# A change to a kernel

A Trainium2 kernel in Tile for eight cores. Each change is traced through the code before it is run; then its result is given, and at the end why.

## The inputs

From the reference program:

~~~python
D_MODEL = 1024
BATCH = 1
SEQ = 2048
DEPTH = 2
CHUNK = 64
N_META = 16
EPS = 1e-6
N_EVEN = (DEPTH + 1) // 2
N_ODD = DEPTH // 2
CONV_W = 4
LRU_WIDTH = D_MODEL
LRU_BLOCKS = 4
LRU_BLOCK = LRU_WIDTH // LRU_BLOCKS
RG_LRU_C = 8.0
SSD_WIDTH = D_MODEL
SSD_HEAD_DIM = 64
SSD_HEADS = SSD_WIDTH // SSD_HEAD_DIM
SSD_GROUPS = 2
SSD_HPG = SSD_HEADS // SSD_GROUPS
SSD_STATE = 128
SSD_CHUNK = CHUNK
SSD_CONV_DIM = SSD_WIDTH + 2 * SSD_GROUPS * SSD_STATE
EVEN_SPLITS = (LRU_WIDTH, 2 * LRU_WIDTH, 2 * LRU_WIDTH + SSD_WIDTH,
               2 * LRU_WIDTH + SSD_WIDTH + SSD_CONV_DIM)
EVEN_IN = 2 * LRU_WIDTH + SSD_WIDTH + SSD_CONV_DIM + SSD_HEADS
EVEN_MIX = LRU_WIDTH + SSD_WIDTH
SB_HEADS = 16
SB_HEAD_DIM = D_MODEL // SB_HEADS
SB_WIDTH = SB_HEADS * SB_HEAD_DIM
SB_BLOCK = 128
ODD_IN = 4 * SB_WIDTH
kernel_name = 'hybrid_rglru_ssd_stickbreaking_meta'
~~~

The reference program's inputs, by name, type and shape, before any split over the cores:

~~~text
x: bfloat16 [1, 2048, 1024]
meta: bfloat16 [16, 1024]
even_norm: bfloat16 [1, 1024]
even_w_in: bfloat16 [1, 1024, 4624]
lru_conv_w: bfloat16 [1, 4, 1024]
lru_conv_b: bfloat16 [1, 1024]
lru_w_a: bfloat16 [1, 4, 256, 256]
lru_b_a: bfloat16 [1, 1024]
lru_w_x: bfloat16 [1, 4, 256, 256]
lru_b_x: bfloat16 [1, 1024]
lru_lambda: bfloat16 [1, 1024]
ssd_conv_w: bfloat16 [1, 4, 1536]
ssd_conv_b: bfloat16 [1, 1536]
ssd_dt_bias: bfloat16 [1, 16]
ssd_a_log: bfloat16 [1, 16]
ssd_d: bfloat16 [1, 16]
ssd_norm: bfloat16 [1, 1024]
even_w_out: bfloat16 [1, 2048, 1024]
odd_norm: bfloat16 [1, 1024]
odd_w_in: bfloat16 [1, 1024, 4096]
odd_w_out: bfloat16 [1, 1024, 1024]
final_norm: bfloat16 [1024]
~~~

## The kernel

This version passes the check below. Parts that the changes do not touch are left out, as marked.

~~~python
from concourse import mybir
import concourse.bass as bass
from concourse.libnrt import ArmIdentity
from concourse.kernels.custom_comms.operand import get_peer_info
BF = mybir.dt.bfloat16
F32 = mybir.dt.float32
AF = mybir.ActivationFunctionType
ALU = mybir.AluOpType
GROUP = [list(range(8))]
L = 272
TT = [(0, 128), (128, 128), (256, 16)]
NWARM = 16
# ... lines 13 to 18 left out
def arm_route(arm):
    me = arm.logical % 8
    base = arm.logical - me
    if me:
        return me, (CORE[base], get_peer_info(arm.pa, CORE[base]).peer_dma_mask)
    return 0, sum(bin(get_peer_info(CORE[base + r], arm.pa).peer_dma_mask).count("1") for r in range(1, 8))
def bc(ap, shape):
    return ap.to_broadcast(shape)
def kernel(tc, ins, outs):
    nc = tc.nc
    out = outs[0]
    V, S, G, T = nc.vector, nc.scalar, nc.gpsimd, nc.tensor
    from contextlib import ExitStack
    with ExitStack() as es:
# ... lines 33 to 40 stand in the diff
        pid_v = nc.vector.partition_id()
        def psj():
            return pj.tile([128, 512], F32, name="psj")
        def psx():
            return px.tile([128, 512], F32, name="psx")
        def pst():
            return pt.tile([128, 1024], BF, name="pst")
        x = ins["x"][0]
        ET = mybir.EngineType
        xt = [keep_p.tile([128, 1024], BF, name=f"xt{i}") for i in range(3)]
        fnb = cp.tile([128, 1024], BF, name="fnb")
        metat = fnb[0:16, :]
        w1 = ins["even_w_in"][0].rearrange("(k p) n -> p k n", p=128)
        wdt = cp.tile([128, 8, 16], BF, name="wdt")
        rowsA = cp.tile([80, 128], BF, name="rowsA")
        rowsB = cp.tile([68, 128], BF, name="rowsB")
        hrow = cp.tile([1, 48], BF, name="hrow")
        wga = cp.tile([128, 8, 256], BF, name="wga")
        wgx = cp.tile([128, 8, 256], BF, name="wgx")
# ... lines 60 to 76 left out
        rl(nc.sync, rowsA[32:40, :], ins["lru_conv_b"][0])
        wc1 = {}
        for c in (8, 6, 7, 0, 1):
            wc1[c] = wchunk(w1[:, :, c * 512:c * 512 + 512])
        nc.sync.dma_start(out=wga[:], in_=ins["lru_w_a"][0].rearrange("b (k p) j -> p (b k) j", p=128))
        nc.sync.dma_start(out=wgx[:], in_=ins["lru_w_x"][0].rearrange("b (k p) j -> p (b k) j", p=128))
        for c in (4, 5, 2, 3):
            wc1[c] = wchunk(w1[:, :, c * 512:c * 512 + 512])
        def w1col(c, k):
            return wc1[c // 4][:, k, (c % 4) * 128:(c % 4) * 128 + 128]
        ident = cp.tile([128, 128], BF, name="ident")
        identf = cp.tile([128, 128], F32, name="identf")
        onesf = cp.tile([128, 128], F32, name="onesf")
        trif = cp.tile([128, 128], F32, name="trif")
# ... lines 91 to 96 stand in the diff
        selb = cp.tile([96, 16, 128], BF, name="selb")
        epst = cp.tile([128, 1], F32, name="epst")
        pws = cp.tile([128, 8], F32, name="pws")
        ftab = cp.tile([128, 8], F32, name="ftab")
        flag = cp.tile([128, 1], F32, name="flag")
        nflag = cp.tile([128, 1], F32, name="nflag")
        LCW, LCB, BA, BX, LAM, SN, ON, SCW, SCB, EN = 0, 32, 40, 48, 56, 64, 72, 80, 128, 140
        prm = cp.tile([128, 160], F32, name="prm")
        def col(b, i):
            return prm[:, b + i:b + i + 1]
        hb = cp.tile([128, 16], F32, name="hb")
        c2 = cp.tile([128, 8], F32, name="c2")
        c2n = cp.tile([128, 8], F32, name="c2n")
        tmp8 = cp.tile([128, 8], F32, name="tmp8")
        hb48 = cp.tile([128, 48], F32, name="hb48")
        nega = cp.tile([128, 16], F32, name="nega")
        dcol = cp.tile([128, 8], F32, name="dcol")
        h1 = keep_p.tile([128, 8, L], BF, name="h1")
# ... lines 115 to 117 left out
        with tc.sbuf_pool(name="l1", bufs=1) as l1, tc.sbuf_pool(name="l1r", bufs=2) as l1r, tc.sbuf_pool(name="l1d", bufs=3) as l1d, tc.manual_schedule(engines={ET.Activation, ET.PE, ET.DVE, ET.Pool}):
# ... lines 119 to 125 left out
            V.memset(selb[:], 0.0)
            V.memset(onesf[:], 1.0)
            V.memset(epst[:], EPS)
            V.memset(onesb[:], 1.0)
# ... lines 130 to 134 left out
            S.activation(tmp8[:, 0:1], epst[:], AF.Exp)
            wsrc = selb[:, 0:4, :].rearrange("p h c -> p (h c)")
            def warm(n):
                w = pst()[:].bitcast(F32)
                for _ in range(n):
                    T.matmul(w, selb[:, 0, :], wsrc, start=True, stop=True)
            warm(NWARM)
            G.affine_select(out=identf[:], in_=onesf[:], pattern=[[-1, 128]], compare_op=ALU.is_equal, fill=0.0, base=0, channel_multiplier=1)
# ... lines 143 to 148 left out
            for q in range(3):
                G.affine_select(out=sel[:], in_=sel[:], pattern=[[-1, 16]], compare_op=ALU.not_equal, fill=1.0, base=-32 * q, channel_multiplier=1)
            V.tensor_copy(flag[:], ftab[:, bass.ds(pid_v, 1)])
            V.tensor_copy(ident[:], identf[:])
            V.tensor_scalar(nflag[:], flag[:], -1.0, 1.0, ALU.mult, ALU.add)
            for i in range(2):
                S.activation(mtf[:, i * 1024:i * 1024 + 1024], xt[i][:, :], AF.Square, scale=1.0 / 32, accum_out=ss[:, i:i + 1])
            V.tensor_scalar(xt[2][0:16, :], xt[2][0:16, :], nflag[0:16, :], None, ALU.mult)
            V.tensor_scalar(metat, metat, flag[0:16, :], None, ALU.mult)
            V.tensor_tensor(xt[2][0:16, :], xt[2][0:16, :], metat, ALU.add)
            S.activation(mtf[0:16, 2048:3072], xt[2][0:16, :], AF.Square, scale=1.0 / 32, accum_out=ss[0:16, 2:3])
            V.tensor_scalar(ss[:, 0:2], ss[:, 0:2], EPS, None, ALU.add)
            G.tensor_tensor(ss[:, 0:2], ss[:, 0:2], pws[:, 0:2], ALU.pow)
            for i in range(2):
                V.tensor_scalar(us[i], xt[i][:], ss[:, i:i + 1], None, ALU.mult)
            V.tensor_scalar(ss[0:16, 2:3], ss[0:16, 2:3], EPS, None, ALU.add)
            G.tensor_tensor(ss[0:16, 2:3], ss[0:16, 2:3], pws[0:16, 0:1], ALU.pow)
            V.tensor_scalar(us[2][0:16, :], xt[2][0:16, :], ss[0:16, 2:3], None, ALU.mult)
            ps = pst()
            T.transpose(ps[:, 0:68], rowsB[:], ident[0:68, 0:68])
            warm(11)
            V.tensor_copy(prm[:, 80:148], ps[:, 0:68])
            G.affine_select(out=trif[:], in_=onesf[:], pattern=[[1, 128]], compare_op=ALU.is_ge, fill=0.0, base=0, channel_multiplier=-1)
            def dg(t):
                diag = l1d.tile([128, 4, 128], BF, name="diag")
                w = prm[:, LCW + t:LCW + t + 25:8] if t < 8 else prm[:, SCW + t - 8:SCW + t - 8 + 37:12]
                G.tensor_tensor(diag[:], ident[:].unsqueeze(1).to_broadcast([128, 4, 128]), w.unsqueeze(2).to_broadcast([128, 4, 128]), ALU.mult)
                return diag
            order = (8, 9, 10, 11, 0, 1, 2, 3, 4, 5, 6, 7)
            sdiag = [dg(8 + order[0]), dg(8 + order[1])]
            for k in range(8):
                if k % 2:
                    ps = psx()[:].bitcast(BF)
                else:
                    ps = pst()[:]
                for i, (o, n) in enumerate(XT):
                    T.transpose(ps[:, o:o + n], us[i][0:n, k * 128:k * 128 + 128], ident[0:n, 0:n])
# ... lines 186 to 207 left out
            def dt_a():
                ps = psx()
                for i, (o, n) in enumerate(TT):
                    for k in range(8):
                        T.matmul(ps[0:n, i * 16:i * 16 + 16], uT[:, k, o:o + n], wdt[:, k, :], start=(k == 0), stop=(k == 7))
                for i, (o, n) in enumerate(TT):
                    V.tensor_tensor(dt[0:n, i, :], ps[0:n, i * 16:i * 16 + 16], hb48[0:n, 0:16], ALU.add)
                V.tensor_scalar(tmp8[:], prm[:, LAM:LAM + 8], -1.0, None, ALU.mult)
                S.activation(dt[:], dt[:], AF.Softplus)
                S.activation(tmp8[:], tmp8[:], AF.Softplus)
# ... lines 218 to 222 left out
            def dt_b():
                ps = psx()
                T.matmul(ps[:, 0:16], trif[:], adt[:, 0, :], start=True, stop=True)
                T.matmul(ps[:, 16:32], onesf[:], adt[:, 0, :], start=True, stop=False)
                T.matmul(ps[:, 16:32], trif[:], adt[:, 1, :], start=False, stop=True)
                T.matmul(ps[0:16, 32:48], onesf[:, 0:16], adt[:, 0, :], start=True, stop=False)
                T.matmul(ps[0:16, 32:48], onesf[:, 0:16], adt[:, 1, :], start=False, stop=False)
                T.matmul(ps[0:16, 32:48], trif[0:16, 0:16], adt[0:16, 2, :], start=False, stop=True)
                T.matmul(ps[:, 48:64], onesf[:], adt[:, 0, :], start=True, stop=False)
                T.matmul(ps[:, 48:64], onesf[:], adt[:, 1, :], start=False, stop=False)
                T.matmul(ps[:, 48:64], onesf[0:16, :], adt[0:16, 2, :], start=False, stop=True)
                return ps
            def dt_b2(ps):
# ... lines 236 to 238 left out
                V.tensor_tensor(dend[:], cum[:, 3:4, :].to_broadcast([128, 3, 16]), cum[:, 0:3, :], ALU.subtract)
                S.activation(dend[:], dend[:], AF.Exp)
                S.activation(etot[:], cum[:, 3, :], AF.Exp)
                V.tensor_scalar(ncum[:], cum[:, 0:3, :], -1.0, None, ALU.mult)
                V.memset(cs[:], 0.0)
            def dt_c():
                ps = psx()
                for i, (o, n) in enumerate(TT):
                    T.transpose(ps[0:16, o:o + n], cum[0:n, i, :], identf[0:n, 0:n])
                return ps
            def dt_c2(ps):
                V.tensor_copy(cT0[:], ps[0:16, 0:L])
                V.tensor_copy(cs[0:16, 0:L], cT0[:])
                V.tensor_tensor(cT[:], cT0[:], cs[0:16, 0:L], ALU.subtract)
                V.tensor_copy(cm[:], cT[:])
                V.tensor_copy(cs[32:48, 0:L], cm[:])
                V.tensor_tensor(cT[:], cT[:], cm[:], ALU.subtract)
# ... lines 256 to 260 left out
            def decay_c():
                ps = psx()
                T.matmul(ps[0:16, 0:256], onesb[0:96, 0:16], csC[:].rearrange("p h t -> p (h t)"), start=True, stop=True)
                V.tensor_tensor(dC[:], ps[0:16, 0:256].rearrange("p (h t) -> p h t", h=16), ncum[0:16, 2, :].unsqueeze(2).to_broadcast([16, 16, 16]), ALU.add)
                V.tensor_scalar(dC[:], dC[:], 0.0, None, ALU.min)
                S.activation(dC[:], dC[:], AF.Exp)
                S.activation(ecT[:], cT0[:], AF.Exp)
            def decay(h):
                ps = psx()
                T.matmul(ps[:, 0:416], selb[:, h, :], cs[:], start=True, stop=False)
                T.matmul(ps[:, 0:416], ident[:], mask[:], start=False, stop=True)
                S.activation(MT[:, h, 0:272], ps[:, 0:272], AF.Exp, bias=ncum[:, 0, h:h + 1])
                S.activation(MT[:, h, 272:416], ps[:, 272:416], AF.Exp, bias=ncum[:, 1, h:h + 1])
            EB = l1.tile([128, 8, L], BF, name="EB")
            def ebro(j):
                ps = psx()
                T.matmul(ps[:, 0:L], selh[:, j, :], ecT[:], start=True, stop=True)
                S.copy(EB[:, j, :], ps[:, 0:L])
# ... lines 279 to 287 left out
            def conv(diag, raw):
                q = psj()
                T.matmul(q[:, 0:L], diag[:, 3, :], raw[:], start=True, stop=False)
                for k in (2, 1, 0):
                    d = 3 - k
                    T.matmul(q[:, d:L], diag[:, k, :], raw[:, 0:L - d], start=False, stop=(k == 0))
# ... lines 294 to 299 left out
            SS = l1.tile([128, 8, 132], BF, name="SS")
            SR = l1.tile([128, 8, 132], BF, name="SR")
            gm = l1.tile([128, 2, 416], BF, name="gm")
            gmC = l1.tile([16, 2, 16], BF, name="gmC")
            def sconv(t, diag, raw, act):
                q = conv(diag, raw)
                if act:
                    S.activation(xbc[:, t, :], q[:, 0:L], AF.Silu, bias=col(SCB, t))
                else:
                    V.tensor_scalar(xbc[:, t, :], q[:, 0:L], col(SCB, t), None, ALU.add)
            def lconv(t, diag, raw):
                q = conv(diag, raw)
                V.tensor_scalar(lx[:, t, :], q[:, 0:L], col(LCB, t), None, ALU.add)
            def gmat(g):
# ... lines 314 to 318 left out
                S.copy(gm[:, g, :], ps[:, 0:416])
                V.tensor_tensor(gmC[:, g, :], ps[0:16, 416:432], trif[0:16, 0:16], ALU.mult)
            def xtok(t):
                ps = pst()
                for i, (o, n) in enumerate(TT):
                    T.transpose(ps[0:n, i * 128:i * 128 + 128], xbc[:, t, o:o + n], ident[:])
                if t >= 8:
                    S.copy(Bt[:, 0:2, (t - 8) * 128:(t - 8) * 128 + 128], ps[:, 0:256].rearrange("p (i c) -> p i c", i=2))
                    S.copy(Bt[0:16, 2, (t - 8) * 128:(t - 8) * 128 + 128], ps[0:16, 256:384])
# ... lines 328 to 402 left out
            with tc.collective(replica_groups=GROUP, shared_outs=[SR[:]], sems=1) as cc:
                inc = cc.remote_dma_broadcast_einops(SR[:], SS[:], remote_sem=cc.sems[0], rearrange="R p S f -> S p R f")
                cc.wait_inc(cc.sems[0], inc, acquire=[SR[:]])
# ... lines 406 to 419 left out
            def gates(t):
# ... lines 421 to 428 left out
                S.activation(tr[:, t, :], p[:, 0:L], AF.Tanh, scale=0.5, bias=hb[:, t:t + 1], accum_out=lsum[:, t:t + 1])
                S.activation(bb[:, t, :], p2[:, 0:L], AF.Tanh, scale=0.5, bias=hb[:, 8 + t:9 + t])
                S.activation(aa[:, t, :], tr[:, t, :], AF.Exp, scale=c2[:, t:t + 1], bias=c2[:, t:t + 1])
                S.activation(th[:, t, :], tr[:, t, :], AF.Tanh, scale=c2n[:, t:t + 1], bias=c2n[:, t:t + 1])
            def gates2(t):
                sq = l1r.tile([128, L], F32, name="sq")
                G.tensor_tensor(sq[:], aa[:, t, :], aa[:, t, :], ALU.mult)
                V.scalar_tensor_tensor(bb[:, t, :], bb[:, t, :], 1.0, lx[:, t, :], ALU.add, ALU.mult)
                V.scalar_tensor_tensor(th[:, t, :], sq[:], 1.0, th[:, t, :], ALU.add, ALU.mult)
            ch = l1.tile([128, 8, 128], F32, name="ch")
            CO = Xe[:, 1].rearrange("p h q -> p (h q)").rearrange("p (j c) -> p j c", j=8)
            SI = l1.tile([128, 8, 128], BF, name="SI")
            et = l1.tile([128, 8, 2], F32, name="et")
            diagD = Xe[:, 0].rearrange("p h q -> p (h q)").rearrange("p (j c) -> p j c", j=8)
            def chain(r):
                if r == 0:
                    V.memset(ch[:, 0, :], 0.0)
                    G.memset(CO[:, 0, :], 0.0)
                    V.tensor_tensor(et[:], SR[:, :, 128:130], SR[:, :, 130:132], ALU.add)
                for a in range(2):
                    V.scalar_tensor_tensor(ch[:, r + 1, a * 64:a * 64 + 64], ch[:, r, a * 64:a * 64 + 64],
                                           et[:, r, a:a + 1], SR[:, r, a * 64:a * 64 + 64], ALU.mult, ALU.add)
                G.tensor_copy(CO[:, r + 1, :], ch[:, r + 1, :])
            def chain_end():
                with tc.collective(replica_groups=GROUP, shared_outs=[SI[:]], sems=1) as cc:
                    inc = cc.remote_dma_broadcast_einops(SI[:], CO, remote_sem=cc.sems[0], rearrange="R p S f -> S p R f")
                    cc.wait_inc(cc.sems[0], inc, acquire=[SI[:]])
# ... lines 456 to 458 left out
            lconv(*lp.pop(0))
# ... lines 460 to 464 left out
            for t in range(2, 8):
                if t + 1 < 8:
                    lp.append((t + 1, ldiag[t + 1], evac(proj(t + 1))))
                    if t + 2 < 8:
                        ldiag.append(dg(t + 2))
                lconv(*lp.pop(0))
# ... lines 471 to 487 left out
            LS = l1.tile([128, 16], F32, name="LS")
            LR = l1.tile([128, 8, 16], F32, name="LR")
            lv = LS[:].rearrange("p (a t) -> p a t", a=2)
            V.tensor_reduce(lpre[:], tr[:, :, 0:16], mybir.AxisListType.X, ALU.add)
            V.scalar_tensor_tensor(lsum[:], lsum[:], 256.0, lpre[:], ALU.add, ALU.subtract)
            V.tensor_tensor(lsum[:], lsum[:], c2[:], ALU.mult)
            S.activation(lv[:, 0, :], lsum[:], AF.Exp)
            for t in range(6, 8):
                gates2(t)
            G.tensor_tensor(diagD, ident[:].unsqueeze(1).to_broadcast([128, 8, 128]), dcol[:].unsqueeze(2).to_broadcast([128, 8, 128]), ALU.mult)
            G.tensor_tensor(Xd[:, 0:2], Xd[:, 0:2], dt[:, 0:2, :].unsqueeze(3).to_broadcast([128, 2, 16, 64]), ALU.mult)
            G.tensor_tensor(Xd[0:16, 2], Xd[0:16, 2], dt[0:16, 2, :].unsqueeze(2).to_broadcast([16, 16, 64]), ALU.mult)
# ... lines 500 to 505 left out
            for t in range(8):
                V.scalar_tensor_tensor(bb[:, t, :], th[:, t, :], 0.5, bb[:, t, :], ALU.mult, ALU.mult)
                V.tensor_tensor_scan(hl[:, t, 0:16], aa[:, t, 0:16], bb[:, t, 0:16], 0.0, ALU.mult, ALU.add)
                V.tensor_scalar(ini[:, t:t + 1], hl[:, t, 15:16], flag[:], None, ALU.mult)
                V.tensor_tensor_scan(hl[:, t, 16:272], aa[:, t, 16:272], bb[:, t, 16:272], ini[:, t:t + 1], ALU.mult, ALU.add)
            V.tensor_copy(lv[:, 1, :], hl[:, :, 271])
            with tc.collective(replica_groups=GROUP, shared_outs=[LR[:]], sems=1) as cc:
                inc = cc.remote_dma_broadcast_einops(LR[:], LS[:], remote_sem=cc.sems[0], repeat="R p f -> S p R f")
                cc.wait_inc(cc.sems[0], inc, acquire=[LR[:]])
            for t in range(8):
                p = proj(16 + t)
                S.activation(zs[:, t, :], p[:, 0:L], AF.Silu)
# ... lines 518 to 521 left out
            def ssq(acc, sq2, first, last):
                if first:
                    acc.append(pst()[:].bitcast(F32))
                    T.matmul(acc[-1][:, 0:8], mask[0:1, 0:128], onesb[0:1, 0:8], start=True, stop=False)
                for i, (o, n) in enumerate(TT):
                    T.matmul(acc[-1][0:n, i:i + 1], sq2[:, o:o + n], onesb[:, 0:1], start=False, stop=False)
                if last:
                    T.matmul(acc[-1][:, 0:8], mask[0:1, 0:128], onesb[0:1, 0:8], start=False, stop=True)
            def rstd_a(pcols, inv):
                rs = l1r.tile([128, 3], F32, name="rs")
                rh = l1r.tile([128, 2, 3], BF, name="rh")
                V.tensor_scalar(rs[:], pcols, inv, EPS, ALU.mult, ALU.add)
                G.tensor_tensor(rs[:], rs[:], pws[:, 0:3], ALU.pow)
                V.tensor_copy(rh[:, 0, :], rs[:])
                V.tensor_tensor(rh[:, 1, :], rs[:], rh[:, 0, :], ALU.subtract)
                return rh
            def rstd_b(rh):
                pb = psx()
                for i, (o, n) in enumerate(TT):
                    for q in range(2):
                        T.matmul(pb[:, o:o + n], rh[0:n, q, i:i + 1].to_broadcast([n, 128]), ident[0:n, 0:n], start=(q == 0), stop=(q == 1))
                return pb
            rbs = l1.tile([128, 2, L], F32, name="rbs")
            def ynorm(g, rh):
                rb = rstd_b(rh)
                S.copy(rbs[:, g, :], rb[:, 0:L])
# ... lines 548 to 552 left out
            def carries():
# ... lines 554 to 558 left out
                V.tensor_tensor_scan(fl(chh), fl(ca), fl(cb), 0.0, ALU.mult, ALU.add)
                V.tensor_tensor(ini[:], ini[:], chh[:, :, bass.ds(pid_v, 1)].rearrange("p t o -> p (t o)"), ALU.add)
            def lscan(j):
                V.tensor_tensor_scan(hl[:, j, 16:272], aa[:, j, 16:272], bb[:, j, 16:272], ini[:, j:j + 1], ALU.mult, ALU.add)
                G.tensor_tensor(mixed[:, j, :], hl[:, j, :], gs[:, j, :], ALU.mult)
            sqs = []
            for j in range(8):
# ... lines 566 to 581 left out
                V.tensor_tensor(t1[:], yd[:, 0:L], t1[:], ALU.add)
                G.tensor_tensor(yb[:, j, :], t1[:], zs[:, j, :], ALU.mult)
                p = proj(8 + j)
                S.activation(gs[:, j, :], p[:, 0:L], AF.Silu)
                sq2 = l1r.tile([128, L], BF, name="sq2")
                S.activation(sq2[:], yb[:, j, :], AF.Square)
                sqs.append(sq2)
# ... lines 589 to 602 left out
            for half in range(2):
                wc.append([wchunk(wo1[:, kk * 8:kk * 8 + 8, half * 512:half * 512 + 512]) for kk in range(2)])
            nc.sync.dma_start(out=fnb[:], in_=ins["final_norm"][:].unsqueeze(0).to_broadcast([128, 1024]))
            pgl = []
            def wout(p, d, ks, last):
                for k in ks:
                    T.matmul(p[:, 0:L], wc[d // 4][k // 8][:, k % 8, (d % 4) * 128:(d % 4) * 128 + 128], mixed[:, k, :], start=False, stop=last and k == ks[-1])
            def wres(p, d):
                for i, (o, n) in enumerate(XT):
                    T.matmul(p[:, o:o + n], xt[i][0:n, d * 128:d * 128 + 128], ident[0:n, 0:n], start=(i == 0), stop=False)
            prev = None
            ph = {}
            for d in range(3):
                ph[d] = psj()
                wres(ph[d], d)
                wout(ph[d], d, list(range(8)), False)
                if d == 1:
                    ynorm(1, rh1)
            for d in range(8):
                if d < 3:
                    p = ph[d]
                    wout(p, d, list(range(8, 16)), True)
                else:
                    p = psj()
                    wres(p, d)
                    wout(p, d, list(range(16)), True)
                S.activation(u2[:, d, :], p[:, 0:L], AF.Copy, scale=col(ON, d))
                sq2 = l1r.tile([128, L], BF, name="sq2")
                S.activation(sq2[:], p[:, 0:L], AF.Square)
                V.tensor_copy(h1[:, d, :], p[:, 0:L])
                if prev is not None:
                    ssq(pgl, prev, d == 1, False)
                prev = sq2
# ... lines 636 to 641 stand in the diff
        w2 = ins["odd_w_in"][0].rearrange("(k p) n -> p k n", p=128)
        l2 = es.enter_context(tc.sbuf_pool(name="l2", bufs=1))
        if True:
            kvS = l2.tile([128, 8, 2, L], BF, name="kvS")
            kvR = l2.tile([128, 8, 2, L], BF, name="kvR")
            qS = l2.tile([128, 8, 256], BF, name="qS")
            qR = l2.tile([128, 8, 256], BF, name="qR")
            g2 = l2.tile([128, 8, 256], BF, name="g2")
            wc2 = {}
            for c in (2, 3, 4, 5, 0, 1, 6, 7):
                wc2[c] = wchunk(w2[:, :, c * 512:c * 512 + 512])
            def proj2(c, lo):
                p = psj()
                for k in range(8):
                    T.matmul(p[:, 0:L - lo], wc2[c // 4][:, k, (c % 4) * 128:(c % 4) * 128 + 128], u2[:, k, lo:L], start=(k == 0), stop=(k == 7))
                return p
            def norm2():
                rs = l2.tile([128, 3], F32, name="rs2")
                rh = l2.tile([128, 2, 3], BF, name="rh2")
                V.tensor_scalar(rs[:], pg[:, 0:3], 1.0 / 1024, EPS, ALU.mult, ALU.add)
                G.tensor_tensor(rs[:], rs[:], pws[:, 0:3], ALU.pow)
                V.tensor_copy(rh[:, 0, :], rs[:])
                V.tensor_tensor(rh[:, 1, :], rs[:], rh[:, 0, :], ALU.subtract)
                pb = psx()
                for i, (o, n) in enumerate(TT):
                    for q in range(2):
                        T.matmul(pb[:, o:o + n], rh[0:n, q, i:i + 1].to_broadcast([n, 128]), ident[0:n, 0:n], start=(q == 0), stop=(q == 1))
                S.copy(r2[:], pb[:, 0:L])
                S.mul(r2q[:], pb[:, 16:272], 0.125)
            kvp = [proj2(8 + j, 0) for j in range(3)]
            norm2()
            for kv in range(2):
                for j in range(8):
                    p = kvp[j] if kv == 0 and j < 3 else proj2(8 + 8 * kv + j, 0)
                    V.tensor_tensor(kvS[:, j, kv, :], p[:, 0:L], r2[:], ALU.mult)
            for j in range(8):
                p = proj2(j, 16)
                V.tensor_tensor(qS[:, j, :], p[:, 0:256], r2q[:], ALU.mult)
            with tc.collective(replica_groups=GROUP, shared_outs=[kvR[:], qR[:]], sems=2) as cc:
                inc = cc.remote_dma_broadcast_einops(kvR[:], kvS[:], remote_sem=cc.sems[0], rearrange="R p S a f -> S p R a f")
# ... lines 682 to 847 stand in the diff
                    V.tensor_scalar(ssum[:, 0:1], ssum[:, 0:1], EPS, None, ALU.add)
                    G.tensor_tensor(ssum[:, 0:1], ssum[:, 0:1], pws[:, 0:1], ALU.pow)
                    for c in range(2):
                        V.scalar_tensor_tensor(fin[:, i, c * 512:c * 512 + 512], ph[c][:], ssum[:, 0:1], fnb[:, c * 512:c * 512 + 512], ALU.mult, ALU.mult)
                    for arm in tc.SwitchCoreId((mybir.EngineType.Pool, mybir.EngineType.SP), n=128):
                        me, mask = arm_route(arm)
                        if me:
                            pa, m = mask
                            cc.remote_dma(fall[:, i, me - 1, :], fin[:, i, :], remote_sem=cc.sems[i], pid=pa.pnc, routing_id=pa.rid, dma_engine_mask=m)
                        else:
                            if i == 0:
                                cc.wait_entry_barrier(synchronizes=[fall[:]])
                            nc.sync.dma_start(out=outr[i, :, 0, :], in_=fin[:, i, :])
                            cc.wait_inc(cc.sems[i], mask, acquire=[fall[:, i, :, :]])
                            nc.sync.dma_start(out=outr[i, :, 1:8, :], in_=fall[:, i, :, :])
~~~

## The check

Each version is built for the chip and then run in the instruction-level simulator with its race detector on. The run must end, and the outputs must be finite and agree with the reference within bounds. A version can fail by a data race, a semaphore race, a deadlock, NaN or inf, wrong values, a read of memory that it has not written, or a refusal by the build. The simulator fills memory that was never written with NaN and refuses most reads of bytes that still belong to an earlier tile. Tile gives a tile its slot at its first write; tiles of one tag take their slots in the order in which the code first writes them, while other ready work may be reordered; a deadlock over slots is found when the kernel is built. The race detector takes semaphore waits and drains, with what follows from them, as order. Queue order serves between TensorE's matmuls and transposes, except in the row-tile case below; on another engine it does not order a compute instruction's write after an earlier compute instruction's read, whatever the distance. It also counts as data races, when nothing orders them, two engines on one PSUM bank and 32-partition quadrant, reads included; two matmuls from different row tiles of one tiling mode into one bank and quadrant; and two Pool instructions in which different Q7 cores both read or both write the same 16 partitions, the cores being counted from each operand's start partition. A wait on an engine's compute instruction covers its earlier compute instructions. Most reads of SBUF or PSUM bytes last written under another tensor's name are refused, padding included.

## Change 1, to the kernel above

~~~diff
--- before.py
+++ after.py
@@ -33,8 +33,8 @@
         cp = es.enter_context(tc.sbuf_pool(name="const", bufs=1))
         wp = es.enter_context(tc.sbuf_pool(name="wts", bufs=5))
         keep_p = es.enter_context(tc.sbuf_pool(name="keep", bufs=1))
-        pt = es.enter_context(tc.psum_pool(name="pt", bufs=2))
         e1s = ExitStack()
+        pt = e1s.enter_context(tc.psum_pool(name="pt", bufs=2))
         pj = e1s.enter_context(tc.psum_pool(name="pj", bufs=4))
         px = e1s.enter_context(tc.psum_pool(name="px", bufs=2))
         pid_s = nc.sync.partition_id()
@@ -91,6 +91,7 @@
         onesb = cp.tile([128, 128], BF, name="onesb")
         mneg = cp.tile([128, 128], BF, name="mneg")
         mask = cp.tile([128, 416], BF, name="mask")
+        mmeta = cp.tile([128, 512], BF, name="mmeta")
         ntri = cp.tile([128, 128], BF, name="ntri")
         nones = cp.tile([128, 128], BF, name="nones")
         sel = cp.tile([96, 16], BF, name="sel")
@@ -636,6 +637,8 @@
             ssq(pgl, prev, False, True)
             pg = pgl[0]
             V.memset(nones[:], -1.0)
+            G.memset(mmeta[:], 0.0)
+            G.affine_select(out=mmeta[:], in_=mmeta[:], pattern=[[0, 512]], compare_op=ALU.is_ge, fill=-30000.0, base=15, channel_multiplier=-1)
             G.affine_select(out=ntri[:], in_=nones[:], pattern=[[-1, 128]], compare_op=ALU.is_ge, fill=0.0, base=0, channel_multiplier=1)
             G.memset(mneg[:], 0.0)
             G.affine_select(out=mneg[:], in_=mneg[:], pattern=[[1, 128]], compare_op=ALU.is_gt, fill=-30000.0, base=0, channel_multiplier=-1)
@@ -682,166 +685,202 @@
                 inc2 = cc.remote_dma_broadcast_einops(qR[:], qS[:], remote_sem=cc.sems[1], rearrange="R p S f -> S p R f")
                 cc.wait_inc(cc.sems[0], inc, acquire=[kvR[:]])
                 cc.wait_inc(cc.sems[1], inc2, acquire=[qR[:]])
+            qf = qR[:].rearrange("p r (h t) -> p r h t", h=2)
             for j in range(8):
                 p = proj2(24 + j, 16)
                 V.tensor_tensor(g2[:, j, :], p[:, 0:256], r2[:, 16:272], ALU.mult)
-            S.activation(g2[:], g2[:], AF.Silu)
+                if j % 2:
+                    S.activation(g2[:, j - 1:j + 1, :], g2[:, j - 1:j + 1, :], AF.Silu)
             wo2 = ins["odd_w_out"][0].rearrange("(k p) n -> p k n", p=128)
             wc3 = [wchunk(wo2[:, :, c * 512:c * 512 + 512]) for c in range(2)]
+            def kofs(b):
+                return (0, 0) if b == 16 else (b // 2, 16 + 128 * (b % 2))
             vt = l2.tile([128, 17, 128], BF, name="vt")
-            for b4 in range(4):
+            for b4 in range(0, 17, 4):
+                bs = range(b4, min(b4 + 4, 17))
                 ps = pst()
-                for b in range(4 * b4, 4 * b4 + 4):
-                    o = 16 + 128 * (b % 2)
-                    T.transpose(ps[:, (b % 4) * 128:(b % 4) * 128 + 128], kvR[:, b // 2, 1, o:o + 128], ident[:])
-                V.tensor_copy(vt[:, 4 * b4:4 * b4 + 4, :], ps[:, 0:512].rearrange("p (b c) -> p b c", b=4))
-            ps = pst()
-            T.transpose(ps[0:16, 0:128], kvR[:, 0, 1, 0:16], ident[:])
-            V.tensor_copy(vt[0:16, 16, :], ps[0:16, 0:128])
-            oS = l2.tile([128, 2048], BF, name="oS")
-            oR = l2.tile([128, 8, 256], BF, name="oR")
-            qf = qR[:].rearrange("p r t -> p (r t)")
+                for b in bs:
+                    r, o = kofs(b)
+                    T.transpose(ps[:, (b % 4) * 128:(b % 4) * 128 + 128], kvR[:, r, 1, o:o + 128], ident[:])
+                V.tensor_copy(vt[:, b4:b4 + len(bs), :], ps[:, 0:128 * len(bs)].rearrange("p (b c) -> p b c", c=128))
             e1s.close()
-            with tc.psum_pool(name="pz", bufs=2) as pz, tc.psum_pool(name="po", bufs=2) as po_p, tc.sbuf_pool(name="l2a", bufs=1) as l2a, tc.sbuf_pool(name="l2r", bufs=3) as l2r:
-                def kcols(b, a):
+            oS = [l2.tile([128, 8, 128], BF, name=f"oS{h}") for h in range(2)]
+            oR = [l2.tile([128, 8, 128], BF, name=f"oR{h}") for h in range(2)]
+            with tc.psum_pool(name="pz", bufs=3) as pz, tc.psum_pool(name="po", bufs=2) as po_p, tc.sbuf_pool(name="l2a", bufs=1) as l2a, tc.sbuf_pool(name="l2r", bufs=2) as l2r, tc.manual_schedule(engines={ET.Activation, ET.PE, ET.DVE, ET.Pool}):
+                S.preload_act_table_set("natural_log_exp_and_others")
+                seq = list(range(0, 16, 2)) + list(range(3, 16, 2)) + [1]
+                sp3 = l2a.tile([128, 13, 2, 384], BF, name="sp3")
+                ws = l2a.tile([128, 13, 2, 128], BF, name="ws")
+                def keys(i):
+                    return [i, i - 1, i - 2] if i >= 3 else list(range(i, -1, -1)) + [16]
+                def scores(z, s, b, q, stop):
+                    r, o = kofs(b)
+                    n = q.shape[-1] if len(q.shape) == 2 else q.shape[1] * q.shape[2]
+                    for a in range(2):
+                        T.matmul(z[:, a, s:s + n], kvR[64 * a:64 * a + 64, r, 0, o:o + 128], q[64 * a:64 * a + 64], start=True, stop=stop and b != 16)
                     if b == 16:
-                        return kvR[64 * a:64 * a + 64, 0, 0, 0:16]
-                    o = 16 + 128 * (b % 2)
-                    return kvR[64 * a:64 * a + 64, b // 2, 0, o:o + 128]
-                def zmm(b, lo, hi, stop):
-                    m = 16 if b == 16 else 128
+                        for a in range(2):
+                            T.matmul(z[:, a, s:s + n], ident[:], mmeta[:, 0:n], start=False, stop=stop)
+                def softplus(sp, z, n, pool):
+                    zc = pool.tile([128, 2, 512], F32, name="zc")
+                    V.tensor_scalar(zc[:, :, 0:n], z[:, :, 0:n], 80.0, None, ALU.min)
+                    ln = pool.tile([128, 2, 512], BF, name="ln")
+                    S.activation(zc[:, :, 0:n], zc[:, :, 0:n], AF.Exp)
+                    S.activation(ln[:, :, 0:n], zc[:, :, 0:n], AF.Ln, bias=1.0)
+                    V.tensor_tensor(sp, z[:, :, 0:n], ln[:, :, 0:n], ALU.max)
+                zt, zct, spt, wt_, pot = {}, {}, {}, {}, {}
+                def st_z(n):
+                    i = seq[n]
                     z = pz.tile([128, 2, 512], F32, name="z")
-                    diag = b < 16 and lo == 128 * b
+                    kb = keys(i)
+                    for s, b in enumerate(kb):
+                        scores(z, 128 * s, b, qf[:, i // 2, i % 2, :], False)
                     for a in range(2):
-                        T.matmul(z[0:m, a, 0:hi - lo], kcols(b, a), qf[64 * a:64 * a + 64, lo:hi], start=True, stop=stop and not diag)
-                    if diag:
+                        T.matmul(z[:, a, 0:128], ident[:], mneg[:], start=False, stop=False)
+                    zt[n] = z
+                    w = 128 * len(kb)
+                    zc = l2r.tile([128, 2, 512], F32, name="zc")
+                    V.tensor_scalar(zc[:, :, 0:w], z[:, :, 0:w], 80.0, None, ALU.min)
+                    zct[n] = zc
+                def st_sp(n):
+                    i = seq[n]
+                    w = 128 * len(keys(i))
+                    zc = zct.pop(n)
+                    ln = l2r.tile([128, 2, 512], BF, name="ln")
+                    S.activation(zc[:, :, 0:w], zc[:, :, 0:w], AF.Exp)
+                    S.activation(ln[:, :, 0:w], zc[:, :, 0:w], AF.Ln, bias=1.0)
+                    if i >= 3:
+                        sp = sp3[:, i - 3]
+                    else:
+                        sp = l2r.tile([128, 2, 512], BF, name="sp0")[:, :, 0:w]
+                    V.tensor_tensor(sp, zt[n][:, :, 0:w], ln[:, :, 0:w], ALU.max)
+                    if i >= 3:
+                        G.tensor_tensor(ws[:, i - 3], sp[:, :, 0:128], sp[:, :, 128:256], ALU.add)
+                        G.tensor_tensor(ws[:, i - 3], ws[:, i - 3], sp[:, :, 256:384], ALU.add)
+                    spt[n] = sp
+                def st_w(n):
+                    i = seq[n]
+                    k = len(keys(i))
+                    z, sp = zt.pop(n), spt.pop(n)
+                    for a in range(2):
+                        T.matmul(z[:, a, 0:128 * k], ntri[:], sp[:, a, :], start=False, stop=False)
+                        for d in range(1, k):
+                            T.matmul(z[:, a, 128 * d:128 * k], nones[:], sp[:, a, 0:128 * (k - d)], start=False, stop=(d == k - 1))
+                    w = l2r.tile([128, 2, 512], BF, name="w")
+                    S.activation(w[:, :, 0:128 * k], z[:, :, 0:128 * k], AF.Exp)
+                    wt_[n] = w
+                def st_o(n):
+                    i = seq[n]
+                    w = wt_.pop(n)
+                    kb = keys(i)
+                    po = po_p.tile([128, 512], F32, name="po")
+                    for s, b in enumerate(kb):
                         for a in range(2):
-                            T.matmul(z[:, a, 0:128], ident[:], mneg[:], start=False, stop=stop)
-                    return z
-                def rng(b):
-                    lo = 0 if b == 16 else 128 * b
-                    return lo, min(lo + 384, 2048)
-                spw = l2a.tile([128, 17, 2, 384], BF, name="spw")
-                order = list(range(15, -1, -1)) + [16]
-                for b in order:
-                    lo, hi = rng(b)
-                    m = 16 if b == 16 else 128
-                    z = zmm(b, lo, hi, True)
-                    S.activation(spw[0:m, b, :, 0:hi - lo], z[0:m, :, 0:hi - lo], AF.Softplus)
-                po = {}
-                for bi, b in enumerate(order):
-                    if bi == 5:
-                        wsum = l2a.tile([128, 13, 2, 128], BF, name="wsum")
-                        V.tensor_tensor(wsum[:], spw[:, 3:16, :, 0:128], spw[:, 2:15, :, 128:256], ALU.add)
-                        V.tensor_tensor(wsum[:], wsum[:], spw[:, 1:14, :, 256:384], ALU.add)
-                        wv = wsum[:].rearrange("p i a t -> p (i a) t")
-                        pc = pz.tile([128, 2, 512], F32, name="z")
-                        for q in range(26):
-                            T.matmul(pc[:, 0, q:q + 1], wv[:, q, :], onesb[:, 0:1], start=True, stop=True)
-                        live = l2a.tile([128, 26], F32, name="live")
-                        nlive = l2a.tile([128, 1], F32, name="nlive")
-                        V.tensor_scalar(live[:], pc[:, 0, 0:26], 106.0, 0.0, ALU.is_lt, ALU.add, accum_out=nlive[:])
-                        pc2 = pz.tile([128, 2, 512], F32, name="z")
-                        T.matmul(pc2[0:1, 0, 0:1], nlive[:], onesf[:, 0:1], start=True, stop=True)
-                        nl = l2a.tile([1, 1], mybir.dt.int32, name="nl")
-                        V.tensor_copy(nl[:], pc2[0:1, 0, 0:1])
-                    lo, hi = rng(b)
-                    n = hi - lo
-                    m = 16 if b == 16 else 128
-                    z = zmm(b, lo, hi, False)
-                    for a in range(2):
-                        T.matmul(z[0:m, a, 0:n], ntri[0:m, 0:m], spw[0:m, b, a, 0:n], start=False, stop=(n <= 128))
-                        for nb in ((0, 1, 2) if b == 16 else (b + 1, b + 2)):
-                            o = 128 * nb - lo
-                            if o < n:
-                                T.matmul(z[0:m, a, o:n], nones[:, 0:m], spw[:, nb, a, 0:n - o], start=False, stop=(o + 128 >= n))
-                    w = l2r.tile([128, 2, 384], BF, name="w")
-                    S.activation(w[0:m, :, 0:n], z[0:m, :, 0:n], AF.Exp)
-                    c = lo
-                    while c < hi:
-                        g = c // 512
-                        e = min(hi, 512 * g + 512)
-                        if g not in po:
-                            po[g] = po_p.tile([128, 512], F32, name="po")
-                            T.matmul(po[g][:], mask[0:1, 0:128], selb[0:1, 0:4, :], start=True, stop=False)
-                        last = (b == 16) if g == 0 else (b == 4 * g - 2)
+                            T.matmul(po[64 * a:64 * a + 64, 0:128], vt[:, b, 64 * a:64 * a + 64], w[:, a, 128 * s:128 * s + 128], start=(s == 0), stop=(s == len(kb) - 1))
+                    pot[n] = po
+                def st_ev(n):
+                    i = seq[n]
+                    V.tensor_copy(oS[i % 2][:, i // 2, :], pot.pop(n)[:, 0:128])
+                nls = []
+                def chk_a(h):
+                    pc = po_p.tile([128, 512], F32, name="po")
+                    n = 0
+                    for i in range(4 if h == 0 else 3, 16, 2):
                         for a in range(2):
-                            T.matmul(po[g][64 * a:64 * a + 64, c - 512 * g:e - 512 * g], vt[0:m, b, 64 * a:64 * a + 64], w[0:m, a, c - lo:e - lo], start=False, stop=last)
-                        if last:
-                            S.copy(oS[:, 512 * g:512 * g + 512], po[g][:])
-                        c = e
-                cnt = nc.values_load(nl[0:1, 0:1], min_val=0, max_val=4096, skip_runtime_bounds_check_because="count of at most 3328")
-                with tc.If(cnt > 0):
-                    acc = l2a.tile([128, 2, 512], F32, name="acc")
-                    ah = l2a.tile([128, 2, 512], BF, name="ah")
-                    al = l2a.tile([128, 2, 512], BF, name="al")
-                    for g in range(4):
-                        V.memset(acc[:], 0.0)
-                        t0 = 512 * g
-                        pof = None
-                        blocks = list(range(4 * g, -1, -1)) + [16]
-                        for bi, b in enumerate(blocks):
-                            m = 16 if b == 16 else 128
-                            i0 = max(4 * g, 3 if b == 16 else b + 3)
-                            lo, n = 128 * i0 - t0, 512 - (128 * i0 - t0)
-                            if bi == 0:
-                                pre = range(i0, 4 * g + 4)
-                            elif b != 16 and b + 3 >= 4 * g:
-                                pre = [b + 3]
-                            else:
-                                pre = []
-                            for i in pre:
-                                if i < 3:
-                                    continue
-                                cc_ = 128 * i - t0
-                                V.tensor_tensor(acc[:, :, cc_:cc_ + 128], spw[:, i, :, 0:128], spw[:, i - 1, :, 128:256], ALU.add)
-                                V.tensor_tensor(acc[:, :, cc_:cc_ + 128], acc[:, :, cc_:cc_ + 128], spw[:, i - 2, :, 256:384], ALU.add)
-                            V.tensor_copy(ah[:, :, lo:], acc[:, :, lo:])
-                            V.tensor_tensor(al[:, :, lo:], acc[:, :, lo:], ah[:, :, lo:], ALU.subtract)
-                            z = pz.tile([128, 2, 512], F32, name="z")
-                            for a in range(2):
-                                T.matmul(z[0:m, a, 0:n], kcols(b, a), qf[64 * a:64 * a + 64, t0 + lo:t0 + 512], start=True, stop=True)
-                            spf = l2r.tile([128, 2, 512], BF, name="spf")
-                            S.activation(spf[0:m, :, 0:n], z[0:m, :, 0:n], AF.Softplus)
-                            z = pz.tile([128, 2, 512], F32, name="z")
-                            for a in range(2):
-                                T.matmul(z[0:m, a, 0:n], kcols(b, a), qf[64 * a:64 * a + 64, t0 + lo:t0 + 512], start=True, stop=False)
-                                T.matmul(z[0:m, a, 0:n], ntri[0:m, 0:m], spf[0:m, a, 0:n], start=False, stop=False)
-                                T.matmul(z[0:m, a, 0:n], nones[:, 0:m], ah[:, a, lo:], start=False, stop=False)
-                                T.matmul(z[0:m, a, 0:n], nones[:, 0:m], al[:, a, lo:], start=False, stop=True)
-                            wf = l2r.tile([128, 2, 512], BF, name="wf")
-                            S.activation(wf[0:m, :, 0:n], z[0:m, :, 0:n], AF.Exp)
-                            po1 = po_p.tile([128, 512], F32, name="po")
-                            for a in range(2):
-                                T.matmul(po1[64 * a:64 * a + 64, 0:n], vt[0:m, b, 64 * a:64 * a + 64], wf[0:m, a, 0:n], start=True, stop=True)
-                            if pof is None:
-                                pof = l2a.tile([128, 512], F32, name="pof")
-                                V.memset(pof[:], 0.0)
-                            V.tensor_tensor(pof[:, lo:], pof[:, lo:], po1[:, 0:n], ALU.add)
-                            if b != 16:
-                                V.tensor_tensor(acc[:, :, lo:], acc[:, :, lo:], spf[:, :, 0:n], ALU.add)
-                        V.tensor_tensor(oS[:, t0:t0 + 512], oS[:, t0:t0 + 512], pof[:], ALU.add)
+                            T.matmul(pc[:, n:n + 1], ws[:, i - 3, a, :], onesb[:, 0:1], start=True, stop=True)
+                            n += 1
+                    live = l2a.tile([128, 16], F32, name=f"live{h}")
+                    nlive = l2a.tile([128, 1], F32, name=f"nlive{h}")
+                    V.tensor_scalar(live[:, 0:n], pc[:, 0:n], 106.0, 0.0, ALU.is_lt, ALU.add, accum_out=nlive[:])
+                    nls.append((pc, nlive))
+                def chk_b(h):
+                    pc, nlive = nls[h]
+                    T.matmul(pc[0:1, 64:65], nlive[:], onesf[:, 0:1], start=True, stop=True)
+                    nl = l2a.tile([1, 1], mybir.dt.int32, name=f"nl{h}")
+                    V.tensor_copy(nl[:], pc[0:1, 64:65])
+                    nls[h] = nl
+                def far(h):
+                    cnt = nc.values_load(nls[h][0:1, 0:1], min_val=0, max_val=4096, skip_runtime_bounds_check_because="count of at most 1792")
+                    with tc.If(cnt > 0):
+                        acc = l2a.tile([128, 2, 512], F32, name="acc")
+                        ah = l2a.tile([128, 2, 512], BF, name="ah")
+                        al = l2a.tile([128, 2, 512], BF, name="al")
+                        spf = l2a.tile([128, 2, 512], BF, name="spf")
+                        wf = l2a.tile([128, 2, 512], BF, name="wf")
+                        pof = l2a.tile([128, 512], F32, name="pof")
+                        for g in range(2):
+                            V.memset(acc[:], 0.0)
+                            V.memset(pof[:], 0.0)
+                            seen = 4 * g + 4
+                            for b in list(range(2 * (4 * g + 3) + h - 3, -1, -1)) + [16]:
+                                r0 = max(4 * g, ((0 if b == 16 else b) + 4 - h) // 2)
+                                lo = 128 * (r0 - 4 * g)
+                                n = 512 - lo
+                                for r in range(r0, seen):
+                                    c, i = 128 * (r - 4 * g), 2 * r + h - 3
+                                    V.tensor_tensor(acc[:, :, c:c + 128], sp3[:, i, :, 0:128], sp3[:, i, :, 128:256], ALU.add)
+                                    V.tensor_tensor(acc[:, :, c:c + 128], acc[:, :, c:c + 128], sp3[:, i, :, 256:384], ALU.add)
+                                seen = min(seen, r0)
+                                V.tensor_copy(ah[:, :, 0:n], acc[:, :, lo:])
+                                V.tensor_tensor(al[:, :, 0:n], acc[:, :, lo:], ah[:, :, 0:n], ALU.subtract)
+                                z = pz.tile([128, 2, 512], F32, name="z")
+                                scores(z, 0, b, qf[:, r0:4 * g + 4, h, :], False)
+                                softplus(spf[:, :, 0:n], z, n, l2r)
+                                for a in range(2):
+                                    T.matmul(z[:, a, 0:n], ntri[:], spf[:, a, 0:n], start=False, stop=False)
+                                    T.matmul(z[:, a, 0:n], nones[:], ah[:, a, 0:n], start=False, stop=False)
+                                    T.matmul(z[:, a, 0:n], nones[:], al[:, a, 0:n], start=False, stop=True)
+                                S.activation(wf[:, :, 0:n], z[:, :, 0:n], AF.Exp)
+                                po1 = po_p.tile([128, 512], F32, name="po")
+                                for a in range(2):
+                                    T.matmul(po1[64 * a:64 * a + 64, 0:n], vt[:, b, 64 * a:64 * a + 64], wf[:, a, 0:n], start=True, stop=True)
+                                V.tensor_tensor(pof[:, lo:], pof[:, lo:], po1[:, 0:n], ALU.add)
+                                if b != 16:
+                                    V.tensor_tensor(acc[:, :, lo:], acc[:, :, lo:], spf[:, :, 0:n], ALU.add)
+                            of = oS[h][:, 4 * g:4 * g + 4, :].rearrange("p r t -> p (r t)")
+                            V.tensor_tensor(of, of, pof[:], ALU.add)
+                def period(n):
+                    for st, k in ((st_z, n + 1), (st_sp, n), (st_w, n - 1), (st_o, n - 2), (st_ev, n - 2)):
+                        if 0 <= k < 16:
+                            st(k)
+                for n in range(-1, 12):
+                    period(n)
+                    if n == 9:
+                        chk_a(0)
+                    if n == 10:
+                        chk_b(0)
+                far(0)
+                with tc.collective(replica_groups=GROUP, shared_outs=[oR[0][:], oR[1][:]], sems=2) as cc:
+                    incs = [cc.remote_dma_broadcast_einops(oR[0][:], oS[0][:], remote_sem=cc.sems[0], rearrange="R p S f -> S p R f")]
+                    for n in range(12, 18):
+                        period(n)
+                        if n == 15:
+                            chk_a(1)
+                        if n == 16:
+                            chk_b(1)
+                    far(1)
+                    incs.append(cc.remote_dma_broadcast_einops(oR[1][:], oS[1][:], remote_sem=cc.sems[1], rearrange="R p S f -> S p R f"))
+                    for h in range(2):
+                        cc.wait_inc(cc.sems[h], incs[h], acquire=[oR[h][:]])
             pj = es.enter_context(tc.psum_pool(name="pj2", bufs=4))
-            with tc.collective(replica_groups=GROUP, shared_outs=[oR[:]], sems=1) as cc:
-                inc = cc.remote_dma_broadcast_einops(oR[:], oS[:].rearrange("p (r c) -> p r c", r=8), remote_sem=cc.sems[0], rearrange="R p S f -> S p R f")
-                cc.wait_inc(cc.sems[0], inc, acquire=[oR[:]])
-            og = l2.tile([128, 8, 256], BF, name="og")
-            V.tensor_tensor(og[:], oR[:], g2[:], ALU.mult)
             l3 = es.enter_context(tc.sbuf_pool(name="l3", bufs=1))
             l3r = es.enter_context(tc.sbuf_pool(name="l3r", bufs=2))
+            og = l3.tile([128, 2, 8, 128], BF, name="og")
             fin = l3.tile([128, 2, 1024], BF, name="fin")
             fall = l3.tile([128, 2, 7, 1024], BF, name="fall")
             outr = out[0].rearrange("(r i p) n -> i p r n", r=8, i=2)
-            with tc.collective(replica_groups=GROUP, shared_outs=[fall[:]], sems=2) as cc:
+            with tc.collective(replica_groups=GROUP, shared_outs=[fall[:]], sems=2) as cc, tc.manual_schedule(engines={ET.Activation, ET.PE, ET.DVE, ET.Pool}):
                 for i in range(2):
+                    V.tensor_tensor(og[:, i], oR[i][:], g2[:, :, 128 * i:128 * i + 128], ALU.mult)
                     ph = [psj(), psj()]
                     o = 16 + 128 * i
                     ssum = l3.tile([128, 2], F32, name=f"fs{i}")
                     for c in range(2):
+                        for d in range(4):
+                            T.matmul(ph[c][:, d * 128:d * 128 + 128], h1[:, 4 * c + d, o:o + 128], ident[:], start=(d == 0), stop=False)
+                    for c in range(2):
                         for j in range(8):
-                            T.matmul(ph[c][:], og[:, j, 128 * i:128 * i + 128], wc3[c][:, j, :], start=(j == 0), stop=False)
-                        for d in range(4):
-                            T.matmul(ph[c][:, d * 128:d * 128 + 128], h1[:, 4 * c + d, o:o + 128], ident[:], start=False, stop=(d == 3))
+                            T.matmul(ph[c][:], og[:, i, j, :], wc3[c][:, j, :], start=False, stop=(j == 7))
                         junk = l3r.tile([128, 512], BF, name="junk2")
                         S.activation(junk[:], ph[c][:], AF.Square, scale=1.0 / 32, accum_out=ssum[:, c:c + 1])
                     V.tensor_tensor(ssum[:, 0:1], ssum[:, 0:1], ssum[:, 1:2], ALU.add)
~~~

### Trace

1. The diff, in order.
 - Pools: `pt` (2 tiles of one bank) moves from `es` to `e1s`.
 - Constants: `mmeta` [128,512] BF is added, 1 KiB per partition, written by two Pool instructions.
 - `g2` Silu is done per pair; `vt` is built in groups of four over 17 blocks, with block 16 now a full 128 columns.
 - `oS`, `oR` become two halves by block parity; `pz` goes from 2 to 3 slots, `l2r` from 3 to 2.
 - Attention becomes a pipeline `st_z`, `st_sp`, `st_w`, `st_o`, `st_ev` under manual schedule; Softplus becomes Exp, Ln, max.
 - `chk_a`, `chk_b`, `far` run once per parity; the output collective has two semaphores and two sends.
 - The tail reads `oR[i]`, keeps `og` in `l3`, and puts the residual matmuls first.

2. PSUM space. Before `e1s.close()`: `pt` 2 + `pj` 4 + `px` 2 = 8 banks. Afterwards `z` is [128,2,512] F32, 4096 bytes, two banks; 3 slots make 6, and `po` adds 2, so 8. Does anything use `pt` after the close? `pg` is a `pst()` tile whose last read is in `norm2`, and the `vt` transposes also precede the close. Then `pj2` takes 4 banks once `pz` and `po` have closed. This closes.

3. `mmeta`. `base=15, channel_multiplier=-1` with pattern step 0 keeps 0 where 15 − p ≥ 0 and fills −30000 for p ≥ 16. `ident` times `mmeta` therefore masks rows 16..127 of block 16. `kofs(16)` = (0, 0), so keys and values are columns 0:128 of rank 0, all received bytes. `vt[:, 16]` is now fully written from a transpose of those columns. Closed.

4. Slots. In period n, `st_z(n+1)` is written first, while z(n) and z(n−1) live: three slots. z(n−2) was last read by the Exp in `st_w` one period earlier. `zc(n+1)` with `zc(n)` fills two slots. Across `far(0)`, after period 11, z(12), z(11) and `zc(12)` live, leaving one slot of each for `far`. For `po`: `chk_a(0)` holds one, `st_o(8)` and `st_ev(8)` use the other in period 10, then `chk_b(0)` ends the first. No cycle is found.

5. SBUF. `sp3` 19968 + `ws` 6656 + `l2r` (8192 + 4096 + 4096 + 4096) + `far` tiles 14336 is 61440 bytes. The earlier figure is `spw` 26112 + `wsum` 6656 + `l2r` 16896 + 10240 = 59904. These listed tiles grow by 1536 bytes, and `mmeta` is added; the total cannot be formed because allocations are left out.

6. `st_z`, middle trip n = 3: i = 6, `keys(6)` = [6, 5, 4], offsets 0, 128, 256. Each `scores` call issues
`T.matmul(z[:, a, s:s + n], ..., start=True, stop=stop and b != 16)`.
For one a, `z[:, a, :]` is 512 fp32, exactly one bank. So three matmuls with `start=True` go into one bank, followed by `T.matmul(z[:, a, 0:128], ident[:], mneg[:], start=False, stop=False)`. Question: do the first scores survive that addition?

7. The Trainium skill's PSUM page says that a `first_mm` matmul clears the written-bits, not the data, over the whole 2 KiB bank in the quadrants it writes, and that a later matmul without it adds where the bit is set and overwrites where it is clear. By hand, per a:
 - s = 0: bits set on 0:128.
 - s = 128: all bits cleared, then set on 128:256.
 - s = 256: all cleared, then set on 256:384.
 - `mneg`, `start=False`, on 0:128: bits are clear, so the diagonal scores are overwritten with 0 or −30000, and the bits are set.
The suspicion holds: the diagonal score is gone.

8. Does a different reading of `start` rescue it? `wres` in the unchanged code fills disjoint column ranges of one bank and uses `start=(i == 0)`, and `ssq` opens its bank once with a zero matmul; both are the idiom of a single `first_mm` for later accumulation. `dt_b` and `rstd_b` restart within a bank, but each earlier group is complete before the next start, so nothing is added to it later. Here groups are continued after later starts.

9. `st_sp(3)` reads z before `st_w`: block 0 gives max(0, ln 2) ≈ 0.69 for every unmasked key instead of softplus of the score. Blocks 5 and 4 still hold their scores as data, so their softplus is right.

10. `st_w(3)`: `T.matmul(z[:, a, 0:128 * k], ntri[:], sp[:, a, :], start=False, stop=False)` covers 0:384. Columns 0:128 and 256:384 have their bits set and add; columns 128:256 are clear, so block 5's scores are replaced by the `ntri` product. The `nones` matmuls then add. The exponent for block 5 lacks z and for block 6 lacks z; only block 4 keeps its own score.

11. First trip, i = 0: keys [0, 16]. The start for block 16 clears block 0's bits; its `mmeta` follows and adds properly. Then `mneg` overwrites block 0's scores. Last trip, n = 15, i = 1: keys [1, 0, 16]; block 1 and block 0 lose their scores as in step 10. So all 16 query blocks are affected, on every core.

12. Are the results finite? Exponents are nonpositive sums, plus a score in the last block; w stays finite, and `po` with it. In `po`, each a has its own two quadrants and one `start` at s = 0, so that accumulation is sound. No NaN arises from step 7.

13. Does something fail earlier? `far` calls `scores` once per z, so its group has one start per bank. Its 3-D moving operand against a 2-D output resembles the removed `selb[0:1, 0:4, :]` matmul. `max` reads one PSUM and one SBUF operand, which VectorE allows. Pool touches only SBUF (`ws`, `sp3`). The a = 0 and a = 1 scores come from different row tiles but go to different banks. `S.preload_act_table_set` is a builder call whose details the printed lines do not show.

14. Output collective. `oS[0]` is complete at `st_ev(7)` in period 9, before `far(0)` and its send; `oS[1]` is complete at period 17. Each send has its own semaphore and wait. The tail starts each `ph[c]` bank once, at d = 0, then adds `og`. Sound.

15. Weighing. The repeated `start=True` in one z bank is certain on every schedule, because TensorE issue order fixes the bits. It drops q·k scores from at least one block in every query block, with finite results. Lesser doubts are the SBUF total and unseen builder rules. The forecast is wrong values; the one way through is a loose tolerance on a small attention contribution.

Verdict before the run: it gives wrong values (chance of passing: 6 in 100).

### Result

The version deadlocked.

~~~text
concourse.bass_interp.DeadlockException: Deadlock detected!
Tile z_2740 (needed by I-2727, BassTileConditionalBlock from kernel.py::804) is waiting for a slot of tag 'z' (without tag= or offset=, a tile's tag is its name) of pool 'pz' (bufs=3); only 2 of that tag's slots are held (by z_2651, z_2687), but this control-flow block can't start until as many are free as its body uses.
If the tiles on a line above must be live at the same time, raise bufs= for their tag or give some of them another tag.
Core 0, ins I-3168, InstRemoteDMABroadcastHostgenTriggerAnt from kernel.py::853 deadlocked waiting for instruction I-2727, BassTileConditionalBlock from kernel.py::804 to start in instruction I-3168
Core 0, ins I-3169, InstRegisterAlu from kernel.py::853 deadlocked waiting for instruction I-3168, InstRemoteDMABroadcastHostgenTriggerAnt from kernel.py::853 to start in instruction I-3169
Core 0, ins I-3170, InstRemoteDMABroadcastHostgenTriggerAnt from kernel.py::854 deadlocked waiting for instruction I-3168, InstRemoteDMABroadcastHostgenTriggerAnt from kernel.py::853 to complete in instruction I-3170
Core 0, ins I-3170, InstRemoteDMABroadcastHostgenTriggerAnt from kernel.py::854 deadlocked waiting for instruction I-2856, InstTensorTensor from kernel.py::841 to complete in instruction I-3170
Core 0, ins I-3170, InstRemoteDMABroadcastHostgenTriggerAnt from kernel.py::854 deadlocked waiting for instruction I-3167, InstTensorTensor from kernel.py::841 to complete in instruction I-3170
Core 0, ins I-3170, InstRemoteDMABroadcastHostgenTriggerAnt from kernel.py::854 deadlocked waiting for instruction I-3169, InstRegisterAlu from kernel.py::853 to start in instruction I-3170
Core 0, ins I-3172, InstMatmult from kernel.py::720 deadlocked waiting for instruction I-2727, BassTileConditionalBlock from kernel.py::804 to start in instruction I-3172
[cut]
~~~

## Trying a fix

The message names tag z of pool pz: three slots, two held by z_2651 and z_2687, and the conditional block I-2727 cannot start until its body's slots are free. The held tiles match z(11) and z(12): period(11) writes z(12) in `st_z` and z(11) awaits `st_w`, in period(12), coded after `far(0)`. The body's many z tiles likely use all three slots, so step 4's one free slot is too few. The sends at 853 and 854 follow from this; the message is cut. `zc` has the same slip: zc(12) holds one of two slots. No spare PSUM bank exists for another tag, so here the pipeline is drained before `far(0)`; `far(1)` is already drained. Step 7's fault, repeated `start=True` in one z bank, is separate and is mended in `scores`.

~~~diff
--- before.py
+++ after.py
@@ -718,5 +718,5 @@
                     n = q.shape[-1] if len(q.shape) == 2 else q.shape[1] * q.shape[2]
                     for a in range(2):
-                        T.matmul(z[:, a, s:s + n], kvR[64 * a:64 * a + 64, r, 0, o:o + 128], q[64 * a:64 * a + 64], start=True, stop=stop and b != 16)
+                        T.matmul(z[:, a, s:s + n], kvR[64 * a:64 * a + 64, r, 0, o:o + 128], q[64 * a:64 * a + 64], start=(s == 0), stop=stop and b != 16)
                     if b == 16:
                         for a in range(2):
@@ -840,10 +840,10 @@
                             of = oS[h][:, 4 * g:4 * g + 4, :].rearrange("p r t -> p (r t)")
                             V.tensor_tensor(of, of, pof[:], ALU.add)
-                def period(n):
+                def period(n, first, end):
                     for st, k in ((st_z, n + 1), (st_sp, n), (st_w, n - 1), (st_o, n - 2), (st_ev, n - 2)):
-                        if 0 <= k < 16:
+                        if first <= k < end:
                             st(k)
-                for n in range(-1, 12):
-                    period(n)
+                for n in range(-1, 14):
+                    period(n, 0, 12)
                     if n == 9:
                         chk_a(0)
@@ -853,6 +853,6 @@
                 with tc.collective(replica_groups=GROUP, shared_outs=[oR[0][:], oR[1][:]], sems=2) as cc:
                     incs = [cc.remote_dma_broadcast_einops(oR[0][:], oS[0][:], remote_sem=cc.sems[0], rearrange="R p S f -> S p R f")]
-                    for n in range(12, 18):
-                        period(n)
+                    for n in range(11, 18):
+                        period(n, 12, 16)
                         if n == 15:
                             chk_a(1)
~~~

The first loop now finishes trips 0 to 11 by period 13, so no z, `zc`, `ln` or `po` tile is live at `far(0)`; the second loop starts with z(12) and finishes trip 15 by period 17. One start per z bank leaves later column ranges clear, so they overwrite first and then accumulate. No space is added. Remaining doubts are another reservation by the blocks, reads of z inside an open group, and races the deadlock hid. Passing is more likely than not. Chance of passing: 68 in 100.

The patched version stopped with an error in the simulator.

~~~text
concourse.bass_interp.WorkerFailure: Worker process crashed during simulation: 1 (exit code 1), 2 (exit code 1), 3 (exit code 1), 4 (exit code 1), 5 (exit code 1), 6 (exit code 1), 7 (exit code 1), 8 (exit code 1)
Worker 1 raised RuntimeError: Attempt to read from psum tensor z_2316 but that data is in the middle of an accumulation group.
(The other workers' errors are in this exception's `raised`, and on stderr.)
~~~

### A second try, on top of the first

The deadlock is gone; a fault it hid now shows, and the first patch fell short there. The simulator refuses a read of z_2316 inside an open accumulation group. In `st_z` every `scores` call and the `mneg` matmul have `stop=False`, yet `zc` is computed from z at once, and `st_sp` reads z again for `max`. The first `stop=True` comes in `st_w`. `far` has the same slip: `scores(..., False)` precedes `softplus`. A repair can close the group before these reads. Passing code reads a bank whose last matmul alone stops: `conv` closes columns 3 onward and reads from 0. So a stop on `mneg` should close each bank. `st_w` and `far` then rebuild the scores under a new start, as the kernel before the change did, rather than continue a closed group.

~~~diff
--- before.py
+++ after.py
@@ -737,5 +737,5 @@
                         scores(z, 128 * s, b, qf[:, i // 2, i % 2, :], False)
                     for a in range(2):
-                        T.matmul(z[:, a, 0:128], ident[:], mneg[:], start=False, stop=False)
+                        T.matmul(z[:, a, 0:128], ident[:], mneg[:], start=False, stop=True)
                     zt[n] = z
                     w = 128 * len(kb)
@@ -763,4 +763,8 @@
                     k = len(keys(i))
                     z, sp = zt.pop(n), spt.pop(n)
+                    for s, b in enumerate(keys(i)):
+                        scores(z, 128 * s, b, qf[:, i // 2, i % 2, :], False)
+                    for a in range(2):
+                        T.matmul(z[:, a, 0:128], ident[:], mneg[:], start=False, stop=False)
                     for a in range(2):
                         T.matmul(z[:, a, 0:128 * k], ntri[:], sp[:, a, :], start=False, stop=False)
@@ -825,6 +829,7 @@
                                 V.tensor_tensor(al[:, :, 0:n], acc[:, :, lo:], ah[:, :, 0:n], ALU.subtract)
                                 z = pz.tile([128, 2, 512], F32, name="z")
+                                scores(z, 0, b, qf[:, r0:4 * g + 4, h, :], True)
+                                softplus(spf[:, :, 0:n], z, n, l2r)
                                 scores(z, 0, b, qf[:, r0:4 * g + 4, h, :], False)
-                                softplus(spf[:, :, 0:n], z, n, l2r)
                                 for a in range(2):
                                     T.matmul(z[:, a, 0:n], ntri[:], spf[:, a, 0:n], start=False, stop=False)
~~~

Both banks of z are closed before `zc` and `max` read them. The second pass reuses the same z after those reads, clears the bits once per bank, writes the same masked scores and then adds the `ntri` and `nones` products, so slots and banks are unchanged. The repeated matmuls add instructions but no tile. The risks are a stop rule narrower than the one `conv` shows, and a later race or value fault still hidden. Passing is likelier than not. Chance of passing: 77 in 100.

The patched version passed the check.

The run confirms the cause and cures the deadlock and the refused read; nothing was run on a chip. The drain, `start=(s == 0)` and the score rebuild were not tested apart, and no output shows whether an If body in `far` ran. Given up are the overlap of trips 12 and later with the finish of trips 10 and 11, the start of trip 12 before the first If, and the single computation of the scores.

## Why change 1 failed

What decides the case is that an If is scheduled as one unit: the slots its body uses must be free before it starts, and `tc.manual_schedule` keeps the releases coded after it behind it. The body of `far(0)` allocates `z` 18 times (5 blocks for g = 0, 13 for g = 1). No number is printed for its use; with one slot free the need is at least two, and with three free it starts.

Before change 1 the If also allocated `z`, but every outside `z` and `po` had been read by instructions coded before it, and no manual schedule was around it.

The first try's run showed a second fault: the simulator refuses a read of PSUM inside an open accumulation group. Before the change each group was stopped before Softplus read it. This rule is the check's: by the Trainium skill's PSUM page the hardware allows a synchronised read of a partial sum, and `last_mm` has no observable effect. So the stops and the rebuilt scores of the second try answer the check alone; the drain of the first try is what cures the deadlock.

On a chip. The build stops while the instructions are being ordered, so no program exists and nothing reaches a chip.

The trace in hindsight. Step 4 went wrong. It counted the right state, "leaving one slot of each for `far`", and closed with "No cycle is found". It assumed that one slot is enough, as for straight-line code where each iteration's tile follows the last. It never asked how many slots `z = pz.tile([128, 2, 512], F32, name="z")` inside the If's loops claims, nor whether the tiles held across it are released only after it. `zc` deserved the same question.

Step 13 asked whether something fails earlier and missed the If as well, so the verdict forecast wrong values for a version that never ran. In step 9, "block 0" is a slip for block 6, the one at columns 0:128. That step saw `st_sp` read z before `st_w`, but did not ask whether the group had been stopped by then; it had not.

Steps 6 to 11 describe a further fault, several `start=True` matmuls in one bank before `mneg` accumulates. By the PSUM page it holds, but no run tested it: the build stopped first, and the patched version lacks it through `start=(s == 0)`.

To carry over. When an If is moved into a software pipeline under a manual schedule, list the tiles live across it and released only after it, then compare the slots left of each tag with what the If's body allocates. Either drain the pipeline first, or keep the body's need within what is left. Where a PSUM tile is read between two rounds of matmuls, this simulator also asks that no accumulation group be open on the bytes read; here a stop before the read closes it.
